# A change to a kernel

A Trainium2 kernel in Tile. Each change is traced through the code before it is run; then its result is given, and at the end why.

## The inputs

From the reference program:

~~~python
D_MODEL = 1024
BATCH = 1
SEQ = 256
DEPTH = 2
N_META = 16
D_CONV = 512
CONV_A_WIDTH = 3
DN_HEADS = 4
DN_HEAD_DIM = 128
DN_DIM = DN_HEADS * DN_HEAD_DIM
DN_CONV_WIDTH = 4
DN_CHUNK = 64
D_MIX = D_CONV + DN_DIM
IN_DIM = 3 * D_CONV + 4 * DN_DIM + 2 * DN_HEADS
SWA_HEADS = 16
SWA_KV_HEADS = 4
SWA_HEAD_DIM = 64
SWA_WINDOW = 128
SWA_BLOCK = 128
D_FF = 2816
FFN_CONV_WIDTH = 3
EPS = 1e-6
N_EVEN = (DEPTH + 1) // 2
N_ODD = DEPTH // 2
N_HEADS = 16
HEAD_DIM = D_MODEL // N_HEADS
D_FF_2 = 4 * D_MODEL
N_MIXERS = 2
N_A_LAYERS = (DEPTH + 1) // 2
N_B_LAYERS = DEPTH // 2
NUM_BUCKETS = 32
MAX_DISTANCE = 128
MOBA_BLOCK = 256
MOBA_TOPK = 3
MOBA_Q_CHUNK = 64
DSA_Q_LORA = 256
DSA_KV_LORA = 256
IDX_HEADS = 8
IDX_DIM = 64
DSA_TOPK_MAX = 256
DSA_Q_CHUNK = 128
DSA_IN_DIM = DSA_Q_LORA + DSA_KV_LORA + IDX_DIM + IDX_HEADS
NEG = -1e30
_drawn_inputs = setup_inputs
def setup_inputs(seed=0):
    out = dict(first_inputs(seed))
    for name, value in second_inputs(seed + 1).items():
        if name != "x":
            out[name + "_2"] = value
    return out
def setup_inputs(seed=0):
    import zlib
    import numpy as np
    out = dict(_drawn_inputs(seed))
    spreads = {}
    factors = {'swa_q_norm_w': 5.555,
     'swa_k_norm_w': 5.458,
     'swa_sinks': 8.0,
     'dsa_g_q_2': 3.002,
     'dsa_g_kv_2': 4.969}
    for name, (base, spread) in spreads.items():
        noise = np.random.default_rng([zlib.crc32(name.encode()), seed]).standard_normal(out[name].shape)
        drawn = base * np.exp(spread * noise) if base else spread * noise
        out[name] = __import__('jax').numpy.asarray(drawn.astype(out[name].dtype))
    for name, factor in factors.items():
        out[name] = (out[name] * factor).astype(out[name].dtype)
    return out
~~~

## The kernel

This version passes the check below. Parts that the changes do not touch are left out, as marked.

~~~python
import math
from contextlib import ExitStack
import concourse.bass as bass
import concourse.tile as tile
from concourse import mybir
from concourse._compat import with_exitstack
F32 = mybir.dt.float32
F32R = mybir.dt.float32r
BF16 = mybir.dt.bfloat16
I32 = mybir.dt.int32
AF = mybir.ActivationFunctionType
OP = mybir.AluOpType
AX = mybir.AxisListType
P = 128
D = 1024
NB = D // P
SEQ = 256
META = 16
T1 = META + SEQ
FF1 = 2816
NF1 = FF1 // P
FF2 = 4096
NF2 = FF2 // P
# ... lines 24 to 29 stand in the diff
    at = 0
    for name, n in sizes:
        table[name] = (at, n)
        at += n
    return at
N_SMALL = _columns(SMALL, [
    ("g", 72), ("wba", 64), ("wix", 64), ("a_log", 4), ("dt_bias", 4), ("conv_a", 12), ("dn_conv", 48),
    ("ffn_conv", 132), ("dn_norm", 1), ("qn", 1), ("kn", 1), ("gq", 2), ("gkv", 2), ("sinks", 16),
    ("smeta", 8), ("rel", 16),
])
N_CONST = _columns(CONST, [
# ... lines 41 to 47 stand in the diff
@with_exitstack
def kernel_body(
    ctx: ExitStack,
    tc: tile.TileContext,
    xT: bass.AP,
    small: bass.AP,
    const: bass.AP,
    w_mix: bass.AP,
    w_mix_out: bass.AP,
    swa_wq: bass.AP,
    swa_wk: bass.AP,
    swa_wv: bass.AP,
# ... lines 60 to 74 left out
):
    nc = tc.nc
    act = nc.scalar.activation
    keep = ctx.enter_context(tc.tile_pool(name="keep", bufs=1))
    wraw = ctx.enter_context(tc.tile_pool(name="wraw", bufs=3))
    wsplit = ctx.enter_context(tc.tile_pool(name="wsplit", bufs=3))
    work = ctx.enter_context(tc.tile_pool(name="work", bufs=3))
    tiny = ctx.enter_context(tc.tile_pool(name="tiny", bufs=4))
# ... lines 83 to 85 left out
    ps_st = ctx.enter_context(tc.tile_pool(name="ps_st", bufs=1, space=bass.MemoryType.PSUM))
# ... lines 87 to 91 left out
    xgh = keep.tile([P, NB, T1], F32R, name="xgh")
    xgl = keep.tile([P, NB, T1], F32R, name="xgl")
    ones = keep.tile([P, P], F32, name="ones")
    nc.gpsimd.memset(ones, 1.0)
    def S(name, *shape):
        a, n = SMALL[name]
        ap = sm[:, a:a + n]
        if len(shape) == 2:
            return ap.rearrange("p (a b) -> p a b", b=shape[1])
        if len(shape) == 3:
            return ap.rearrange("p (a b c) -> p a b c", b=shape[1], c=shape[2])
        return ap
    def load_const(pool, first, last):
        a, e = CONST[first][0], sum(CONST[last])
        t = pool.tile([P, e - a], F32, name=f"const_{first}")
        nc.scalar.dma_start(t, const[:, a:e])
        return lambda name: t[:, CONST[name][0] - a:sum(CONST[name]) - a]
    C = load_const(keep, "ident", "blk2")
    ident, blk2 = C("ident"), C("blk2")
    def mm_tile(name="mm"):
        return ps_mm.tile([P, 512], F32, name=name, tag="mm")
    def at_tile(name="at"):
        return ps_at.tile([P, 512], F32, name=name, tag="at")
# ... lines 115 to 122 left out
    def split(h, l, src):
        act(h, src, AF.Copy)
        nc.vector.tensor_sub(l, src, h.bitcast(F32))
    def linear(src, n_out, rhs, consume, T, step=0):
        nk = src.shape[0] // P
        kb = min(nk, 8)
        step = step or 2048 // kb // P * P
        for c in range(0, n_out * P, step):
            w = min(step, n_out * P - c)
            if nk == kb:
                h, l = load_w(src[:, c:c + w], kb, w)
                for m in range(w // P):
                    ps = mm_tile()
                    mm3(ps[:, :T], h, l, m, rhs, 0, kb, nk)
                    consume(c // P + m, ps[:, :T])
                continue
            pss = [mm_tile() for _ in range(w // P)]
            for k0 in range(0, nk, kb):
                kn = min(kb, nk - k0)
                h, l = load_w(src[k0 * P:(k0 + kn) * P, c:c + w], kn, w)
                for m in range(w // P):
                    mm3(pss[m][:, :T], h, l, m, rhs, k0, kn, nk)
                    if k0 + kn == nk:
                        consume(c // P + m, pss[m][:, :T])
# ... lines 147 to 152 left out
    def linear_tok(src, lhs, blocks, consume):
        nk = src.shape[0] // P
        step = 256
        wide = 2048 // nk // step * step
        for c0 in range(0, src.shape[1], wide):
            w = min(wide, src.shape[1] - c0)
            h, l = load_w(src[:, c0:c0 + w], nk, w)
            for c in range(0, w, step):
                for b in blocks:
                    ps = mm_tile()
                    rows = None
                    for k in range(nk):
                        xh, xl = lhs(k, b)
                        rows = xh.shape[1]
                        wh, wl = h[:, k, c:c + step], l[:, k, c:c + step]
                        for i, (x_, w_) in enumerate(((xh, wh), (xl, wh), (xh, wl))):
                            nc.tensor.matmul(ps[:rows, :step], x_, w_, start=(k == 0 and i == 0),
                                             stop=(k == nk - 1 and i == 2))
                    consume(b, c0 + c, ps[:rows, :step])
    def starts(T):
        return [0, P] if T == SEQ else [0, T - SEQ, T - P]
    def bcast_rows(dst_ps, col, T):
        for b, s in enumerate(starts(T)):
            n = (T - SEQ) if (T != SEQ and b == 0) else P
            nc.tensor.transpose(dst_ps[:, s:s + n], col(b, n), ident[:n, :n])
    class Norm:
# ... lines 179 to 181 left out
        def block(self, n):
            T = self.T
            src = xs[:, n, self.off:]
# ... lines 185 to 187 left out
            else:
                sq = work.tile([P, T1], F32, name="n_sq", tag="n_sq", bufs=2)
                act(sq[:, :T], src, AF.Square)
                nc.gpsimd.tensor_add(self.acc[:, :T], self.acc[:, :T], sq[:, :T])
            act(xgh[:, n, :T], src, AF.Copy, scale=g)
            nc.vector.scalar_tensor_tensor(xgl[:, n, :T], src, g, xgh[:, n, :T].bitcast(F32),
                                           op0=OP.mult, op1=OP.subtract)
        def finish(self):
            T = self.T
            st_ = starts(T)
            st = ps_st.tile([P, 512], F32, name="n_st", tag="st")
            for b, s in enumerate(st_):
                nc.tensor.matmul(st[:, b:b + 1], self.acc[:, s:s + P], ones[:, 0:1], start=True, stop=True)
            self.col = rsqrt_cols(st[:, :len(st_)], len(st_), 1.0 / D)
            ps = at_tile("n_bc")
# ... lines 203 to 210 stand in the diff
        for _ in range(3):
            nc.vector.tensor_mul(t, y, y)
            nc.vector.scalar_tensor_tensor(t, t, -0.5, a, op0=OP.mult, op1=OP.mult)
            nc.vector.scalar_tensor_tensor(y, t, 1.5, y, op0=OP.add, op1=OP.mult)
        return y
    def rhs_x(off=0, T=None):
        def f(k):
            e = T1 if T is None else off + T
            return xgh[:, k, off:e], xgl[:, k, off:e]
        return f
    def conv(dst, src, taps, T):
        n = len(taps)
        nc.vector.tensor_scalar(dst, src[:, n - 1:n - 1 + T], taps[n - 1], None, op0=OP.mult)
        for i in range(n - 2, -1, -1):
            nc.vector.scalar_tensor_tensor(dst, src[:, i:i + T], taps[i], dst, op0=OP.mult, op1=OP.add)
    def residual(norm, off, rb=None, x_off=0):
        T = T1 - x_off
        def consume(n, ps):
            dst = xs[:, n, x_off:]
            if rb is None:
                nc.vector.tensor_add(dst, dst, ps)
            else:
                t = work.tile([P, T1], F32, name="res", tag="res", bufs=2)
                nc.vector.tensor_mul(t[:, :T], ps, rb)
                nc.vector.tensor_add(dst, dst, t[:, :T])
            norm.block(n)
        return consume
    def even_mixer(norm, nxt):
        with ExitStack() as cx:
            pool = cx.enter_context(tc.tile_pool(name="em", bufs=1))
            em2 = cx.enter_context(tc.tile_pool(name="em2", bufs=2))
            C = load_const(pool, "tri", "lvl")
# ... lines 243 to 345 left out
                def consume(m, ps):
                    m += m0
                    t = em2.tile([P, 3 + T1], F32, name="cpad", tag="cpad")
                    nc.gpsimd.memset(t[:, 0:3], 0.0)
                    nc.vector.tensor_mul(t[:, 3:], ps, norm.rb)
                    cv = em2.tile([P, T1], F32, name="cv", tag="cv")
                    conv(cv, t, [dn_conv[:, m, i:i + 1] for i in range(4)], T1)
                    act(qkv[:, m], cv, AF.Silu)
# ... lines 354 to 424 left out
                Pm = em2.tile([P, nh, P], F32, name="Pm", tag=f"Pm{c}", bufs=1)
# ... lines 426 to 480 left out
                a = at_tile("oT")
# ... lines 482 to 500 left out
            a = at_tile("s0")
# ... lines 502 to 504 left out
            a = at_tile("om")
# ... lines 506 to 573 left out
    def conv_ffn(layer, norm, off, x_off, nxt):
# ... lines 575 to 578 left out
        with ExitStack() as cx:
            pool = cx.enter_context(tc.tile_pool(name=f"ff{layer}", bufs=1))
            p2 = cx.enter_context(tc.tile_pool(name=f"ff{layer}b", bufs=3))
            hh = pool.tile([P, NF1, Tv], F32R, name="hh")
            hl = pool.tile([P, NF1, Tv], F32R, name="hl")
            for c in range(0, NF1, 2):
                sg = {}
                def gate(m, ps):
# ... lines 587 to 589 left out
                    nc.vector.tensor_mul(t[:, pad:pad + Tg], ps, norm.rb[:, :Tg])
                    cv = p2.tile([P, T1], F32, name="fc", tag="fc")
                    conv(cv[:, :Tv], t, [taps[:, layer, c + m, i:i + 1] for i in range(3)], Tv)
                    sg[m] = p2.tile([P, T1], F32, name="fs", tag="fs")
                    act(sg[m][:, :Tv], cv[:, :Tv], AF.Silu)
                def val(m, ps):
                    t = p2.tile([P, T1], F32, name="fv", tag="fv")
                    nc.vector.tensor_mul(t[:, :Tv], ps, sg[m][:, :Tv])
                    split(hh[:, c + m], hl[:, c + m], t[:, :Tv])
                up = ffn_up[layer]
                linear(up[:, c * P:c * P + 256], 2, rhs_x(0, Tg), gate, Tg)
                linear(up[:, FF1 + c * P:FF1 + c * P + 256], 2, rhs_x(vo, Tv), val, Tv)
# ... lines 602 to 695 stand in the diff
                act(se, se, AF.Exp)
# ... lines 697 to 775 stand in the diff
        C = load_const(pool, "hot", "e32")
        lhs = pool.tile([33, 16], F32, name="rel33")
        nc.vector.tensor_add(lhs, S("rel")[0:33], C("e32")[0:33])
        ps = ps_st.tile([P, 512], F32, name="bv", tag="st")
        nc.tensor.matmul(ps[0:16, 0:383], lhs, C("hot")[0:33, 0:383], start=True, stop=True)
        bv = pool.tile([16, 383], F32, name="bvs")
        act(bv, ps[0:16, 0:383], AF.Copy, scale=-1.0)
        skew = dram.tile([16, P, 384], F32, name="skew")
# ... lines 784 to 793 stand in the diff
            a = at_tile("sc")
            q_ = qT[half * 64:(half + 1) * 64, h // 2]
            k_ = kT[half * 64:(half + 1) * 64, h // 2]
# ... lines 797 to 837 stand in the diff
            p2 = cx.enter_context(tc.tile_pool(name="mo2", bufs=2))
            qT = pool.tile([P, NB, SEQ], F32, name="qT")
            kT = pool.tile([P, NB, SEQ], F32, name="kT")
            V = pool.tile([P, 2, D], F32, name="V")
            oh = pool.tile([P, NB, SEQ], F32R, name="oh")
            ol = pool.tile([P, NB, SEQ], F32R, name="ol")
            rb = norm.rb[:, :SEQ]
            for c in range(4):
                linear(moba_qkv[:, c * 256:c * 256 + 256], 2, rhs_x(0, SEQ),
                       lambda m, ps: nc.vector.scalar_tensor_tensor(qT[:, c * 2 + m], ps, -0.125, rb,
                                                                    op0=OP.mult, op1=OP.mult), SEQ)
                linear(moba_qkv[:, D + c * 256:D + c * 256 + 256], 2, rhs_x(0, SEQ),
                       lambda m, ps: nc.vector.tensor_mul(kT[:, c * 2 + m], ps, rb), SEQ)
                linear_tok(moba_qkv[:, 2 * D + c * 256:2 * D + c * 256 + 256],
# ... lines 852 to 858 stand in the diff
        with ExitStack() as cx:
            pool = cx.enter_context(tc.tile_pool(name="ds", bufs=1))
            p2 = cx.enter_context(tc.tile_pool(name="ds2", bufs=2))
            rb = norm.rb[:, :SEQ]
            C = load_const(pool, "causal", "causal")
            early = pool.tile([P, 8, SEQ], F32, name="early", tag="oh")
            cs, qi = early[:, 0:4], early[:, 4:8]
# ... lines 866 to 868 left out
            st = {}
            def c_block(m0, gname):
                def consume(m, ps):
                    i = m0 + m
                    nc.vector.tensor_mul(cs[:, i], ps, rb)
                    sq = work.tile([P, T1], F32, name="csq", tag="n_sq", bufs=2)
                    act(sq[:, :SEQ], cs[:, i], AF.Square)
                    if m == 0:
                        st[m0] = p2.tile([P, SEQ], F32, name="cacc", tag="xb", bufs=3)
                        nc.gpsimd.tensor_copy(st[m0], sq[:, :SEQ])
                        return
                    nc.gpsimd.tensor_add(st[m0], st[m0], sq[:, :SEQ])
                    t = ps_st.tile([P, 512], F32, name="cst", tag="st")
                    for b in range(2):
                        nc.tensor.matmul(t[:, b:b + 1], st[m0][:, b * P:(b + 1) * P], ones[:, 0:1],
                                         start=True, stop=True)
                    r = rsqrt_cols(t[:, 0:2], 2, 1.0 / 256)
                    a = at_tile("cbc")
                    bcast_rows(a, lambda b, n: r[:, b:b + 1].to_broadcast([P, P]), SEQ)
                    for j in range(2):
                        nc.vector.scalar_tensor_tensor(cs[:, m0 + j], cs[:, m0 + j], S(gname)[:, j:j + 1],
                                                       a[:, :SEQ], op0=OP.mult, op1=OP.mult)
                        split(ch[:, m0 + j], cl[:, m0 + j], cs[:, m0 + j])
# ... lines 892 to 899 left out
            for b in range(2):
                for k in range(NB):
                    s = META + b * P
                    nc.tensor.matmul(wpv[:, b], xs[:, k, s:s + P], wg[:, k], start=(k == 0), stop=(k == NB - 1))
            wi = pool.tile([P, 2, 8], F32, name="wi")
            nc.vector.tensor_mul(wi, wpv, norm.col[:, 0:2, None].to_broadcast([P, 2, 8]))
            nc.vector.tensor_scalar(wi, wi, 8.0 ** -0.5 * 64.0 ** -0.5, None, op0=OP.mult)
            rq = lambda k: (ch[:, k], cl[:, k])
            rkv = lambda k: (ch[:, 2 + k], cl[:, 2 + k])
            linear(dsa_qi, 4, rq, lambda m, ps: act(qi[:, m], ps, AF.Copy), SEQ)
            sc = pool.tile([P, 384], F32, name="scr")
            spans = ((0, P), (P, 3 * P))
            for h in range(8):
                half = h % 2
                a = at_tile("isc")
                q_ = qi[half * 64:(half + 1) * 64, h // 2]
# ... lines 916 to 922 stand in the diff
                    nc.vector.scalar_tensor_tensor(sc[:, s:e], r[:, s:e], wi[:, t, h:h + 1], prev[:, s:e],
                                                   op0=OP.mult, op1=OP.add)
            for i in range(8):
                for s, e in spans:
                    m8 = tiny.tile([P, 8], F32, name="m8", tag="m8")
                    nc.vector.max(m8, sc[:, s:e])
                    nc.vector.match_replace(sc[:, s:e], m8, sc[:, s:e], -3.0 * BIG)
            sel = pool.tile([P, 384], F32, name="sel")
            nc.vector.tensor_scalar(sel, sc, -2.0 * BIG, BIG, op0=OP.is_gt, op1=OP.mult)
            qT = pool.tile([P, NB, SEQ], F32, name="qT")
            kT = pool.tile([P, NB, SEQ], F32, name="kT")
            V = pool.tile([P, 2, D], F32, name="V")
            linear(dsa_uq, NB, rq, lambda m, ps: act(qT[:, m], ps, AF.Copy, scale=-0.125), SEQ)
            linear(dsa_uk, NB, rkv, lambda m, ps: act(kT[:, m], ps, AF.Copy), SEQ)
            linear_tok(dsa_uv, lambda k, b: (ch[:, 2 + k, b * P:(b + 1) * P], cl[:, 2 + k, b * P:(b + 1) * P]),
                       range(2), lambda b, c, ps: act(V[:, b, c:c + 256], ps, AF.Copy))
            def extra(h):
                t = p2.tile([P, 384], F32, name="xb", tag="xb", bufs=3)
                nc.gpsimd.tensor_add(t[:, 0:P], nbias[:, h, P:], sel[:, 0:P])
                nc.gpsimd.tensor_add(t[:, P:], nbias[:, h], sel[:, P:])
                return t[:, 0:P], t[:, P:]
# ... lines 944 to 950 stand in the diff
        with ExitStack() as cx:
            pool = cx.enter_context(tc.tile_pool(name=f"ml{layer}", bufs=1))
            p2 = cx.enter_context(tc.tile_pool(name=f"ml{layer}b", bufs=3))
            hh = pool.tile([P, NF2, SEQ], F32R, name="hh")
            hl = pool.tile([P, NF2, SEQ], F32R, name="hl")
            def up(m, ps):
                r = p2.tile([P, SEQ], F32, name="mr", tag="mr")
                nc.vector.scalar_tensor_tensor(r, ps, 0.0, norm.rb[:, :SEQ], op0=OP.max, op1=OP.mult)
                t = p2.tile([P, SEQ], F32, name="mt", tag="mt")
                act(t, r, AF.Square)
                split(hh[:, m], hl[:, m], t)
            linear(mlp_up[layer], NF2, rhs_x(0, SEQ), up, SEQ)
            linear(mlp_down[layer], NB, lambda k: (hh[:, k], hl[:, k]), residual(nxt, 0, None, META), SEQ)
            nxt.finish()
    class Final(Norm):
        def block(self, n):
            src = xs[:, n, META:]
            if n == 0:
                act(self.acc[:, :SEQ], src, AF.Square)
            else:
                sq = work.tile([P, T1], F32, name="n_sq", tag="n_sq", bufs=2)
# ... lines 972 to 981 left out
    with tc.tile_pool(name="start", bufs=1) as p0:
# ... lines 983 to 1009 left out
    late2 = ctx.enter_context(tc.tile_pool(name="late2", bufs=1))
    nbias = late2.tile([P, 16, 256], F32, name="nbias")
    with tc.tile_pool(name="bias", bufs=1) as bpool:
# ... lines 1013 to 1031 left out
def _constants():
# ... lines 1033 to 1035 left out
    def put(name, val):
        s, n = CONST[name]
        a[:val.shape[0], s:s + n] = val
    same = i[:, None] // 32 == i[None, :] // 32
# ... lines 1040 to 1044 left out
    put("rep", (i[:META, None] == i[None, :] % 32))
    put("hmask", i[:, None] // 32 == np.arange(4)[None, :])
    put("blk2", i[:, None] // 64 == np.arange(2)[None, :])
    pair = (i[:, None] % 2 == 1) & (i[None, :] == i[:, None] - 1)
    put("pair", -1.0 * pair[:, 0::2])
    put("pairT", -1.0 * pair.T[:, 1::2])
    lv = []
    for l in range(1, LEVELS):
        b = 1 << l
        cols = i[(i // b) % 2 == 0]
        lv.append(i[:, None] // b == cols[None, :] // b + 1)
    put("lvl", np.concatenate(lv, 1))
    own = np.where(le.T, 0.0, BIG)
# ... lines 1058 to 1063 stand in the diff
    n = np.maximum(d, 0)
    large = 16 + (np.log(np.maximum(n, 1).astype(np.float32) / 16) / math.log(8.0) * 16).astype(np.int32)
    bucket = np.where(n < 16, n, np.minimum(large, 31))
    hot = np.zeros((33, 384))
    hot[:32, :383] = (np.arange(32)[:, None] == bucket[None, :]) & (d >= 0)[None, :]
    hot[32, :383] = np.where(d < 0, -BIG, 0.0)
    put("hot", hot)
    e32 = np.zeros((33, 16))
    e32[32] = 1.0
    put("e32", e32)
    full = np.zeros((P, P))
    put("causal", np.concatenate([-own, full, -own], 1))
    return a
def _layout(inp):
# ... lines 1078 to 1085 left out
    row = lambda v: np.broadcast_to(v[None, :], (P, v.shape[0]))
# ... lines 1087 to 1091 left out
    parts = dict(
# ... lines 1093 to 1098 left out
        qn=np.concatenate([f("swa_q_norm_w")[0]] * 2)[:, None],
        kn=np.concatenate([f("swa_k_norm_w")[0]] * 2)[:, None],
# ... lines 1101 to 1120 left out
def kernel(**inputs):
# ... lines 1122 to 1128 left out
    for name, a in _layout(inputs).items():
        a = _np.ascontiguousarray(a)
        arrays[f"in_{name}_dram"] = a
        args.append(nc.dram_tensor(f"in_{name}_dram", a.shape, _mybir.dt.from_np(a.dtype), kind="ExternalInput").ap())
    args.append(nc.dram_tensor("out_0_dram", (D, SEQ), _mybir.dt.float32, kind="ExternalOutput").ap())
# ... lines 1134 to 1137 left out
~~~

## The check

Each version is built for the chip and then run in the instruction-level simulator with its race detector on. The run must end, and the outputs must be finite and agree with the reference within bounds. A version can fail by a data race, a semaphore race, a deadlock, NaN or inf, wrong values, a read of memory that it has not written, or a refusal by the build. The simulator fills memory that was never written with NaN and refuses most reads of bytes that still belong to an earlier tile. Tile gives a tile its slot at its first write; tiles of one tag take their slots in the order in which the code first writes them, while other ready work may be reordered; a deadlock over slots is found when the kernel is built. The race detector takes semaphore waits and drains, with what follows from them, as order. Queue order serves between TensorE's matmuls and transposes, except in the row-tile case below; on another engine it does not order a compute instruction's write after an earlier compute instruction's read, whatever the distance. It also counts as data races, when nothing orders them, two engines on one PSUM bank and 32-partition quadrant, reads included; two matmuls from different row tiles of one tiling mode into one bank and quadrant; and two Pool instructions in which different Q7 cores both read or both write the same 16 partitions, the cores being counted from each operand's start partition. A wait on an engine's compute instruction covers its earlier compute instructions. Most reads of SBUF or PSUM bytes last written under another tensor's name are refused, padding included.

## Change 1, to the kernel above

~~~diff
--- before.py
+++ after.py
@@ -24,6 +24,7 @@
 EPS = 1e-6
 BIG = 1e30
 LEVELS = 7
+CAUSAL = ((0, P), (P, 3 * P))
 SMALL = {}
 CONST = {}
 def _columns(table, sizes):
@@ -41,7 +42,7 @@
     ("ident", 128), ("blk2", 2),
     ("tri", 128), ("triM", 128), ("blkM", 128), ("rep", 128), ("hmask", 4), ("pair", 64), ("pairT", 64),
     ("lvl", 64 * (LEVELS - 1)),
-    ("swa", 416), ("smm", 16),
+    ("swa", 416), ("smm", 16), ("vmh", 2),
     ("hot", 384), ("e32", 16),
     ("causal", 384),
 ])
@@ -203,8 +204,8 @@
             bcast_rows(ps, lambda b, n: self.col[:n, b:b + 1].to_broadcast([n, P]), T)
             self.rb = work.tile([P, T1], F32, name="n_rb", tag="n_rb", bufs=2)
             nc.vector.tensor_copy(self.rb[:, :T], ps[:, :T])
-    def rsqrt_cols(src, n, scale):
-        a, y, t = (tiny.tile([P, 16], F32, name=f"rs_{c}", tag=f"rs_{c}")[:, :n] for c in "ayt")
+    def rsqrt_cols(src, n, scale, rows=P):
+        a, y, t = (tiny.tile([P, 16], F32, name=f"rs_{c}", tag=f"rs_{c}")[:rows, :n] for c in "ayt")
         nc.vector.tensor_scalar(a, src, scale, EPS, op0=OP.mult, op1=OP.add)
         nc.vector.tensor_scalar(t.bitcast(I32), a.bitcast(I32), 1, None, op0=OP.logical_shift_right)
         nc.vector.tensor_scalar(y.bitcast(I32), t.bitcast(I32), -1.0, float(0x5F3759DF), op0=OP.mult, op1=OP.add)
@@ -602,94 +603,137 @@
             linear(ffn_down[layer], NB, lambda k: (hh[:, k], hl[:, k]),
                    residual(nxt, x_off, norm.rb[:, vo:Tg], x_off), Tv)
             nxt.finish()
-    def out_transposed(oh, ol, o_tok, m0, t0):
-        a = at_tile("oT")
-        for m in range(2):
-            for t in range(2):
-                nc.tensor.transpose(a[:, (m * 2 + t) * P:(m * 2 + t + 1) * P], o_tok[:, t, m * P:(m + 1) * P], ident)
+    def weigh(p2, L, rd, spans, first, vblocks, oh, ol, m0, t0):
+        for g in range(4):
+            for t, (s, e) in enumerate(spans):
+                nc.vector.tensor_scalar(L[:, g, s:e], L[:, g, s:e], rd[:, t * 4 + g:t * 4 + g + 1], None, op0=OP.mult)
+        PT = []
+        for g in range(4):
+            a = at_tile("pT")
+            (s0, e0), (s1, e1) = spans
+            for i, s in enumerate((s0, s1, s1 + P)):
+                nc.tensor.transpose(a[:, i * P:(i + 1) * P], L[:, g, s:s + P], ident)
+            pt = p2.tile([P, 384], F32, name="pt", tag="pt", bufs=4)
+            if g % 2:
+                act(pt, a[:, :384], AF.Copy)
+            else:
+                nc.vector.tensor_copy(pt, a[:, :384])
+            PT.append(pt)
+        o = at_tile("pv")
+        for pr in range(2):
+            c = pr * SEQ
+            if first:
+                first(o[:, c:c + SEQ], pr)
+            for b, (q0, w) in enumerate(((0, SEQ), (P, P))):
+                for half in range(2):
+                    nc.tensor.matmul(o[half * 64:(half + 1) * 64, c + q0:c + SEQ], vblocks(pr * 2 + half, b),
+                                     PT[pr * 2 + half][:, b * SEQ:b * SEQ + w],
+                                     start=(b == 0 and not first), stop=(b == 1))
         dst = slice(t0, t0 + SEQ)
-        split(oh[:, m0:m0 + 2, dst], ol[:, m0:m0 + 2, dst], a.rearrange("p (m i) -> p m i", i=SEQ))
+        split(oh[:, m0:m0 + 2, dst], ol[:, m0:m0 + 2, dst], o.rearrange("p (m i) -> p m i", i=SEQ))
     def swa_mixer(norm, nxt):
         with ExitStack() as cx:
             pool = cx.enter_context(tc.tile_pool(name="sw", bufs=1))
             p2 = cx.enter_context(tc.tile_pool(name="sw2", bufs=2))
-            C = load_const(pool, "swa", "smm")
+            C = load_const(pool, "swa", "vmh")
             kT = pool.tile([P, 2, 2, T1], F32, name="kT")
-            qT = pool.tile([P, NB, T1], F32, name="qT")
-            V = pool.tile([P, 3, 256], F32, name="V")
-            qw = pool.tile([P, 1], F32, name="qw")
-            nc.vector.tensor_scalar(qw, S("qn"), -0.125, None, op0=OP.mult)
+            qT = pool.tile([P, NB, 2 + SEQ], F32, name="qT")
+            V = pool.tile([P, 2, 256], F32, name="V")
+            M0 = META - 2
+            kw = pool.tile([P, 1], F32, name="kw")
+            nc.vector.scalar_tensor_tensor(kw, S("qn"), -0.125, S("kn"), op0=OP.mult, op1=OP.mult)
             nsink = pool.tile([P, 16], F32, name="nsink")
             nc.vector.tensor_scalar(nsink, S("sinks"), -1.0, None, op0=OP.mult)
             nsm = pool.tile([P, 8], F32, name="nsm")
             nc.vector.tensor_scalar(nsm, S("smeta"), -1.0, None, op0=OP.mult)
-            def normed(src, base, w, put):
-                pend = []
-                def consume(m, ps):
-                    s_ = p2.tile([P, T1], F32, name="hs", tag="hs", bufs=4)
-                    nc.vector.tensor_mul(s_, ps, norm.rb)
-                    sq = work.tile([P, T1], F32, name="hsq", tag="n_sq", bufs=2)
-                    act(sq, s_, AF.Square)
-                    if not pend:
-                        pend.append(ps_st.tile([P, 512], F32, name="hst", tag="st"))
-                    i = len(pend) - 1
-                    for b, s in enumerate(starts(T1)):
-                        nc.tensor.matmul(pend[0][:, b * 4 + i * 2:b * 4 + i * 2 + 2], sq[:, s:s + P], blk2,
-                                         start=True, stop=True)
-                    pend.append((m, s_))
-                    if len(pend) == 3:
-                        r = rsqrt_cols(pend[0][:, 0:12], 12, 1.0 / 64)
-                        rx = p2.tile([P, 3, 2, P], F32, name="rx", tag="rx")
-                        act(rx.rearrange("p b i (h d) -> p (b i h) d", d=64),
-                            r[:, 0:12, None].to_broadcast([P, 12, 64]), AF.Copy)
-                        for i, (mm, ss) in enumerate(pend[1:]):
-                            ps2 = at_tile("hbc")
-                            bcast_rows(ps2, lambda b, n: rx[:n, b, i], T1)
-                            put(mm, ss, ps2[:, :T1])
-                        pend.clear()
-                return consume
-            def put_k(m, s_, b_):
-                w = S("kn")
-                nc.vector.scalar_tensor_tensor(kT[:, 0, m], s_, w, b_, op0=OP.mult, op1=OP.mult)
-                nc.vector.scalar_tensor_tensor(kT[0:64, 1, m], s_[64:128], w[64:128], b_[64:128],
-                                               op0=OP.mult, op1=OP.mult)
-                nc.vector.scalar_tensor_tensor(kT[64:128, 1, m], s_[0:64], w[0:64], b_[0:64],
-                                               op0=OP.mult, op1=OP.mult)
-            def put_q(m, s_, b_):
-                nc.vector.scalar_tensor_tensor(qT[:, m], s_, qw, b_, op0=OP.mult, op1=OP.mult)
-            linear(swa_wk, 2, rhs_x(), normed(None, 0, None, put_k), T1)
-            tb = [(0, META), (META, P), (META + P, P)]
-            linear_tok(swa_wv, lambda k, b: (xgh[:, k, tb[b][0]:tb[b][0] + tb[b][1]],
-                                             xgl[:, k, tb[b][0]:tb[b][0] + tb[b][1]]), range(3),
-                       lambda b, c, ps: act(V[:tb[b][1], b, c:c + 256], ps, AF.Copy,
-                                            scale=norm.col[:tb[b][1], b:b + 1]))
+            r2 = pool.tile([P, 2], F32, name="r2")
+            nc.vector.tensor_mul(r2, norm.col[:, 1:3], norm.col[:, 1:3])
+            ks, kst = [], ps_st.tile([P, 512], F32, name="kst", tag="st")
+            def k_block(m, ps):
+                s_ = p2.tile([P, T1], F32, name="ks", tag="ks")
+                nc.vector.tensor_mul(s_, ps, norm.rb)
+                sq = work.tile([P, T1], F32, name="ksq", tag="n_sq", bufs=2)
+                act(sq, s_, AF.Square)
+                for b, s in enumerate(starts(T1)):
+                    nc.tensor.matmul(kst[:, b * 4 + m * 2:b * 4 + m * 2 + 2], sq[:, s:s + P], blk2,
+                                     start=True, stop=True)
+                ks.append(s_)
+            linear(swa_wk, 2, rhs_x(), k_block, T1)
+            vT = pool.tile([P, 2, T1], F32, name="vT")
+            linear(swa_wv, 2, rhs_x(), lambda m, ps: nc.vector.tensor_mul(vT[:, m], ps, norm.rb), T1)
+            kr = rsqrt_cols(kst[:, 0:12], 12, 1.0 / 64)
+            kx = pool.tile([P, 3, 2, P], F32, name="kx")
+            act(kx.rearrange("p b m (h d) -> p (b m h) d", d=64), kr[:, 0:12, None].to_broadcast([P, 12, 64]), AF.Copy)
+            for m, s_ in enumerate(ks):
+                a = at_tile("kbc")
+                bcast_rows(a, lambda b, n: kx[:n, b, m], T1)
+                nc.vector.scalar_tensor_tensor(kT[:, 0, m], s_, kw, a[:, :T1], op0=OP.mult, op1=OP.mult)
+                for d_, s0 in ((0, 64), (64, 0)):
+                    act(kT[d_:d_ + 64, 1, m], kT[s0:s0 + 64, 0, m], AF.Copy)
+            a = at_tile("vt")
+            for b in range(2):
+                for m in range(2):
+                    nc.tensor.transpose(a[:, b * 256 + m * P:b * 256 + (m + 1) * P],
+                                        vT[:, m, META + b * P:META + (b + 1) * P], ident)
+            act(V.rearrange("p b d -> p (b d)"), a, AF.Copy)
+            vm4 = pool.tile([P, 2, 4, META], F32, name="vm4")
+            nc.gpsimd.tensor_copy(vm4, vT[:, :, None, 0:META].to_broadcast([P, 2, 4, META]))
+            a = at_tile("vmt")
+            for m in range(2):
+                nc.tensor.transpose(a[0:64, m * P:(m + 1) * P], vm4[:, m].rearrange("p a b -> p (a b)"), ident)
+            Vm = pool.tile([META, 256], F32, name="Vm")
+            act(Vm, a[0:META, 0:256], AF.Copy)
+            VmB = pool.tile([64, 4, 2, 64], F32, name="VmB")
+            nc.vector.tensor_mul(VmB, a[0:64, 0:256].rearrange("p (k d) -> p k d", d=64)[:, :, None]
+                                 .to_broadcast([64, 4, 2, 64]),
+                                 C("vmh")[0:64, None, :, None].to_broadcast([64, 4, 2, 64]))
             oh = pool.tile([P, NB, 2 + SEQ], F32R, name="oh")
             ol = pool.tile([P, NB, 2 + SEQ], F32R, name="ol")
             mask = C("swa")
             def key(kv, half):
                 return kT[half * 64:(half + 1) * 64, 0 if kv % 2 == half else 1, kv // 2]
-            def group(kv):
+            def queries(kv):
+                st = ps_st.tile([P, 512], F32, name="qst", tag="st")
+                def consume(m, ps):
+                    act(qT[:, kv * 2 + m], ps, AF.Copy)
+                    sq = work.tile([P, T1], F32, name="qsq", tag="n_sq", bufs=2)
+                    act(sq[:, :SEQ], ps[:, 2:], AF.Square)
+                    for t in range(2):
+                        nc.tensor.matmul(st[:, t * 4 + m * 2:t * 4 + m * 2 + 2], sq[:, t * P:(t + 1) * P], blk2,
+                                         start=True, stop=True)
+                linear(swa_wq[:, kv * 256:(kv + 1) * 256], 2, rhs_x(M0), consume, 2 + SEQ)
+                ss = tiny.tile([P, 8], F32, name="qss", tag="qss")
+                nc.vector.tensor_mul(ss.rearrange("p (t g) -> p t g", g=4),
+                                     st[:, 0:8].rearrange("p (t g) -> p t g", g=4),
+                                     r2[:, :, None].to_broadcast([P, 2, 4]))
+                r = rsqrt_cols(ss, 8, 1.0 / 64)
+                f = tiny.tile([P, 8], F32, name="qf", tag="qf")
+                nc.vector.tensor_mul(f.rearrange("p (t g) -> p t g", g=4), r.rearrange("p (t g) -> p t g", g=4),
+                                     norm.col[:, 1:3, None].to_broadcast([P, 2, 4]))
+                return f
+            def scores(kv, f):
+                L = p2.tile([P, 4, 416], F32, name="L", tag="L")
                 nm = tiny.tile([P, 8], F32, name="nm", tag="nm")
                 sums = tiny.tile([P, 8], F32, name="sums", tag="sums")
-                Ps = []
                 for g in range(4):
                     h = kv * 4 + g
                     half = h % 2
                     a = at_tile("sc")
                     k_ = key(kv, half)
                     q_ = qT[half * 64:(half + 1) * 64, h // 2]
-                    nc.tensor.matmul(a[:, 0:144], q_[:, META:META + P], k_[:, 0:144], start=True, stop=True)
-                    nc.tensor.matmul(a[:, 144:416], q_[:, META + P:], k_, start=True, stop=True)
-                    L = p2.tile([P, 416], F32, name="L", tag="L", bufs=6)
+                    nc.tensor.matmul(a[:, 0:144], q_[:, 2:2 + P], k_[:, 0:144], start=True, stop=True)
+                    nc.tensor.matmul(a[:, 144:416], q_[:, 2 + P:], k_, start=True, stop=True)
                     for t, (s, e) in enumerate(((0, 144), (144, 416))):
                         i = t * 4 + g
-                        nc.vector.tensor_tensor_reduce(L[:, s:e], a[:, s:e], mask[:, s:e], 1.0, nsink[:, h:h + 1],
-                                                       op0=OP.add, op1=OP.min, accum_out=nm[:, i:i + 1])
+                        nc.vector.tensor_tensor_reduce(L[:, g, s:e], a[:, s:e], mask[:, s:e], f[:, i:i + 1],
+                                                       nsink[:, h:h + 1], op0=OP.add, op1=OP.min,
+                                                       accum_out=nm[:, i:i + 1])
                     for t, (s, e) in enumerate(((0, 144), (144, 416))):
                         i = t * 4 + g
-                        act(L[:, s:e], L[:, s:e], AF.Exp, bias=nm[:, i:i + 1], scale=-1.0,
+                        act(L[:, g, s:e], L[:, g, s:e], AF.Exp, bias=nm[:, i:i + 1], scale=-1.0,
                             accum_out=sums[:, i:i + 1])
-                    Ps.append(L)
+                return L, nm, sums
+            def mix(kv, L, nm, sums):
                 se = tiny.tile([P, 8], F32, name="se", tag="se")
                 nmv, sev = (t.rearrange("p (t g) -> p t g", g=4) for t in (nm, se))
                 nc.vector.tensor_sub(sev, nmv, nsink[:, None, kv * 4:kv * 4 + 4].to_broadcast([P, 2, 4]))
@@ -697,79 +741,82 @@
                 nc.vector.tensor_add(sums, sums, se)
                 rd = tiny.tile([P, 8], F32, name="rd", tag="rd")
                 nc.vector.reciprocal(rd, sums)
-                o_tok = p2.tile([P, 2, 256], F32, name="o_tok", tag="o_tok")
-                vk = V[:, :, kv * 64:(kv + 1) * 64]
-                for t, base, blocks in ((0, 0, 2), (1, 144, 3)):
-                    PT = []
-                    for b in range(blocks):
-                        a = at_tile("pT")
-                        s = base + (0, META, META + P)[b]
-                        n = META if b == 0 else P
-                        for g in range(4):
-                            nc.tensor.transpose(a[:n, g * P:(g + 1) * P], Ps[g][:, s:s + n], ident)
-                        pt = p2.tile([P, 4, P], F32, name="pt", tag="pt", bufs=4)
-                        if b == 2:
-                            act(pt[:n].rearrange("p g i -> p (g i)"), a[:n], AF.Copy)
-                        else:
-                            nc.vector.tensor_copy(pt[:n].rearrange("p g i -> p (g i)"), a[:n])
-                        PT.append((pt, n))
-                    o = at_tile("pv")
-                    for g in range(4):
-                        for b, (pt, n) in enumerate(PT):
-                            nc.tensor.matmul(o[:, g * 64:(g + 1) * 64], pt[:n, g], vk[:n, b], start=(b == 0),
-                                             stop=(b == blocks - 1))
-                    nc.vector.tensor_mul(o_tok[:, t].rearrange("p (g d) -> p g d", d=64),
-                                         o[:, 0:256].rearrange("p (g d) -> p g d", d=64),
-                                         rd[:, t * 4:t * 4 + 4, None].to_broadcast([P, 4, 64]))
-                out_transposed(oh, ol, o_tok, kv * 2, 2)
+                Pm = p2.tile([P, 2, 4, META], F32, name="Pm", tag="Pm")
+                for t, s in enumerate((0, 144)):
+                    nc.vector.tensor_mul(Pm[:, t], L[:, :, s:s + META],
+                                         rd[:, t * 4:t * 4 + 4, None].to_broadcast([P, 4, META]))
+                a = at_tile("pmT")
+                for t in range(2):
+                    nc.tensor.transpose(a[0:64, t * P:(t + 1) * P], Pm[:, t].rearrange("p g j -> p (g j)"), ident)
+                pmt = p2.tile([64, SEQ], F32, name="pmt", tag="pmt")
+                act(pmt, a[0:64, 0:SEQ], AF.Copy)
+                def first(o, pr):
+                    r = slice(pr * 32, pr * 32 + 32)
+                    nc.tensor.matmul(o, VmB[r, kv].rearrange("p a d -> p (a d)"), pmt[r], start=True, stop=False)
+                weigh(p2, L, rd, ((META, 144), (144 + META, 416)), first,
+                      lambda g, b: V[:, b, kv * 64:(kv + 1) * 64], oh, ol, kv * 2, 2)
+            def meta():
+                qm = pool.tile([P, NB, 2], F32, name="qm")
+                nc.vector.tensor_mul(qm, qT[:, :, 0:2], norm.rb[:, None, M0:META].to_broadcast([P, NB, 2]))
+                sqm = pool.tile([P, NB, 2], F32, name="sqm")
+                nc.vector.tensor_mul(sqm, qm, qm)
+                qm, sqm = (t.rearrange("p m i -> p (m i)") for t in (qm, sqm))
+                st = ps_st.tile([P, 512], F32, name="mst", tag="st")
+                for kv in range(4):
+                    nc.tensor.matmul(st[0:4, kv * 2:kv * 2 + 2], sqm[:, kv * 4:kv * 4 + 4], blk2, start=True, stop=True)
+                fm = rsqrt_cols(st[0:4, 0:8], 8, 1.0 / 64, 4)
+                Lm = pool.tile([4, 4, 2, META], F32, name="Lm")
+                for half in range(2):
+                    a = at_tile("ms")
+                    for kv in range(4):
+                        nc.tensor.matmul(a[0:4, kv * META:(kv + 1) * META],
+                                         qm[half * 64:(half + 1) * 64, kv * 4:kv * 4 + 4],
+                                         key(kv, half)[:, 0:META], start=True, stop=True)
+                    nc.vector.tensor_mul(Lm[:, :, half], a[0:4, 0:64].rearrange("p (k j) -> p k j", j=META),
+                                         fm.rearrange("p (k h) -> p k h", h=2)[:, :, half:half + 1]
+                                         .to_broadcast([4, 4, META]))
+                Lv = Lm.rearrange("p k h j -> p (k h) j")
+                nc.vector.tensor_add(Lv, Lv, C("smm")[0:4, None, :].to_broadcast([4, 8, META]))
+                nmm = pool.tile([4, 8], F32, name="nmm")
+                nc.vector.tensor_reduce(nmm, Lv, axis=AX.X, op=OP.min)
+                nc.vector.tensor_tensor(nmm, nmm, nsm[0:4], op=OP.min)
+                nc.vector.tensor_sub(Lv, Lv, nmm[:, :, None].to_broadcast([4, 8, META]))
+                act(Lv, Lv, AF.Exp, scale=-1.0)
+                dnm = pool.tile([4, 8], F32, name="dnm")
+                nc.vector.tensor_reduce(dnm, Lv, axis=AX.X, op=OP.add)
+                esm = pool.tile([4, 8], F32, name="esm")
+                nc.vector.tensor_sub(esm, nmm, nsm[0:4])
+                act(esm, esm, AF.Exp)
+                nc.vector.tensor_add(dnm, dnm, esm)
+                rdm = pool.tile([4, 8], F32, name="rdm")
+                nc.vector.reciprocal(rdm, dnm)
+                a = at_tile("mpT")
+                for i in range(8):
+                    nc.tensor.transpose(a[0:META, i * 4:i * 4 + 4], Lv[:, i], ident[0:4, 0:4])
+                pm = pool.tile([META, 8, 4], F32, name="pm")
+                nc.vector.tensor_copy(pm.rearrange("p a b -> p (a b)"), a[0:META, 0:32])
+                a = at_tile("mpv")
+                for kv in range(4):
+                    for half in range(2):
+                        i = kv * 2 + half
+                        nc.tensor.matmul(a[0:4, i * 64:(i + 1) * 64], pm[:, i], Vm[:, kv * 64:(kv + 1) * 64],
+                                         start=True, stop=True)
+                om = pool.tile([4, 8, 64], F32, name="om")
+                nc.vector.tensor_mul(om, a[0:4].rearrange("p (a d) -> p a d", d=64),
+                                     rdm[:, :, None].to_broadcast([4, 8, 64]))
+                a = at_tile("moT")
+                for kv in range(4):
+                    nc.tensor.transpose(a[:, kv * 4:kv * 4 + 4],
+                                        om[:, kv * 2:kv * 2 + 2].rearrange("p a d -> p (a d)"), ident[0:4, 0:4])
+                split(oh[:, :, 0:2], ol[:, :, 0:2], a[:, 0:16].rearrange("p (m i) -> p m i", i=2))
+            f = queries(0)
             for kv in range(4):
-                linear(swa_wq[:, kv * 256:(kv + 1) * 256], 2, rhs_x(),
-                       normed(None, 0, None, lambda m, s_, b_, kv=kv: put_q(kv * 2 + m, s_, b_)), T1)
-                group(kv)
-            qm = pool.tile([P, 16], F32, name="qm")
-            nc.gpsimd.tensor_copy(qm.rearrange("p (m i) -> p m i", i=2), qT[:, :, META - 2:META])
-            Lm = pool.tile([4, 4, 2, META], F32, name="Lm")
-            for half in range(2):
-                a = at_tile("ms")
-                for kv in range(4):
-                    nc.tensor.matmul(a[0:4, kv * META:(kv + 1) * META],
-                                     qm[half * 64:(half + 1) * 64, kv * 4:kv * 4 + 4],
-                                     key(kv, half)[:, 0:META], start=True, stop=True)
-                nc.vector.tensor_add(Lm[:, :, half], a[0:4, 0:64].rearrange("p (k j) -> p k j", j=META),
-                                     C("smm")[0:4, None, :].to_broadcast([4, 4, META]))
-            Lv = Lm.rearrange("p k h j -> p (k h) j")
-            nmm = pool.tile([4, 8], F32, name="nmm")
-            nc.vector.tensor_reduce(nmm, Lv, axis=AX.X, op=OP.min)
-            nc.vector.tensor_tensor(nmm, nmm, nsm[0:4], op=OP.min)
-            nc.vector.tensor_sub(Lv, Lv, nmm[:, :, None].to_broadcast([4, 8, META]))
-            act(Lv, Lv, AF.Exp, scale=-1.0)
-            dnm = pool.tile([4, 8], F32, name="dnm")
-            nc.vector.tensor_reduce(dnm, Lv, axis=AX.X, op=OP.add)
-            esm = pool.tile([4, 8], F32, name="esm")
-            nc.vector.tensor_sub(esm, nmm, nsm[0:4])
-            act(esm, esm, AF.Exp)
-            nc.vector.tensor_add(dnm, dnm, esm)
-            rdm = pool.tile([4, 8], F32, name="rdm")
-            nc.vector.reciprocal(rdm, dnm)
-            a = at_tile("mpT")
-            for i in range(8):
-                nc.tensor.transpose(a[0:META, i * 4:i * 4 + 4], Lv[:, i], ident[0:4, 0:4])
-            pm = pool.tile([META, 8, 4], F32, name="pm")
-            nc.vector.tensor_copy(pm.rearrange("p a b -> p (a b)"), a[0:META, 0:32])
-            a = at_tile("mpv")
-            for kv in range(4):
-                for half in range(2):
-                    i = kv * 2 + half
-                    nc.tensor.matmul(a[0:4, i * 64:(i + 1) * 64], pm[:, i], V[0:META, 0, kv * 64:(kv + 1) * 64],
-                                     start=True, stop=True)
-            om = pool.tile([4, 8, 64], F32, name="om")
-            nc.vector.tensor_mul(om, a[0:4].rearrange("p (a d) -> p a d", d=64),
-                                 rdm[:, :, None].to_broadcast([4, 8, 64]))
-            a = at_tile("moT")
-            for kv in range(4):
-                nc.tensor.transpose(a[:, kv * 4:kv * 4 + 4],
-                                    om[:, kv * 2:kv * 2 + 2].rearrange("p a d -> p (a d)"), ident[0:4, 0:4])
-            split(oh[:, :, 0:2], ol[:, :, 0:2], a[:, 0:16].rearrange("p (m i) -> p m i", i=2))
+                S_ = scores(kv, f)
+                if kv < 3:
+                    f = queries(kv + 1)
+                else:
+                    meta()
+                mix(kv, *S_)
             linear(swa_wo, NB, lambda k: (oh[:, k], ol[:, k]), residual(nxt, 0, None, META - 2), 2 + SEQ)
             nxt.finish()
     def build_bias(pool):
@@ -784,10 +831,10 @@
         nc.scalar.dma_start(skew[:, :, 0:383], bv[:, None, :].to_broadcast([16, P, 383]))
         win = bass.AP(tensor=skew.tensor, offset=skew.offset + 127, ap=[[383, P], [P * 384, 16], [1, 256]])
         nc.scalar.dma_start(nbias, win)
-    def causal_group(p2, c, qT, kT, V, oh, ol, extra):
+    def causal_scores(p2, c, qT, kT, extra):
         nm = tiny.tile([P, 8], F32, name="nm", tag="nm")
         sums = tiny.tile([P, 8], F32, name="sums", tag="sums")
-        Ps = []
+        L = p2.tile([P, 4, 384], F32, name="L", tag="L")
         for g in range(4):
             h = c * 4 + g
             half = h % 2
@@ -797,41 +844,18 @@
             nc.tensor.matmul(a[:, 0:P], q_[:, 0:P], k_[:, 0:P], start=True, stop=True)
             nc.tensor.matmul(a[:, P:3 * P], q_[:, P:], k_, start=True, stop=True)
             add = extra(h)
-            L = p2.tile([P, 384], F32, name="L", tag="L", bufs=5)
-            for t, (s, e) in enumerate(((0, P), (P, 3 * P))):
+            for t, (s, e) in enumerate(CAUSAL):
                 i = t * 4 + g
-                nc.vector.tensor_tensor_reduce(L[:, s:e], a[:, s:e], add[t], 1.0, 3.0e38,
+                nc.vector.tensor_tensor_reduce(L[:, g, s:e], a[:, s:e], add[t], 1.0, 3.0e38,
                                                op0=OP.add, op1=OP.min, accum_out=nm[:, i:i + 1])
-            for t, (s, e) in enumerate(((0, P), (P, 3 * P))):
+            for t, (s, e) in enumerate(CAUSAL):
                 i = t * 4 + g
-                act(L[:, s:e], L[:, s:e], AF.Exp, bias=nm[:, i:i + 1], scale=-1.0, accum_out=sums[:, i:i + 1])
-            Ps.append(L)
+                act(L[:, g, s:e], L[:, g, s:e], AF.Exp, bias=nm[:, i:i + 1], scale=-1.0, accum_out=sums[:, i:i + 1])
+        return L, sums
+    def causal_mix(p2, c, V, oh, ol, L, sums):
         rd = tiny.tile([P, 8], F32, name="rd", tag="rd")
         nc.vector.reciprocal(rd, sums)
-        o_tok = p2.tile([P, 2, 256], F32, name="o_tok", tag="o_tok")
-        for t, base, blocks in ((0, 0, 1), (1, P, 2)):
-            PT = []
-            for b in range(blocks):
-                a = at_tile("pT")
-                s = base + b * P
-                for g in range(4):
-                    nc.tensor.transpose(a[:, g * P:(g + 1) * P], Ps[g][:, s:s + P], ident)
-                pt = p2.tile([P, 4, P], F32, name="pt", tag="pt", bufs=4)
-                if b == 1:
-                    act(pt.rearrange("p g i -> p (g i)"), a, AF.Copy)
-                else:
-                    nc.vector.tensor_copy(pt.rearrange("p g i -> p (g i)"), a)
-                PT.append(pt)
-            o = at_tile("pv")
-            for g in range(4):
-                h = c * 4 + g
-                for b, pt in enumerate(PT):
-                    nc.tensor.matmul(o[:, g * 64:(g + 1) * 64], pt[:, g], V[:, b, h * 64:(h + 1) * 64],
-                                     start=(b == 0), stop=(b == blocks - 1))
-            nc.vector.tensor_mul(o_tok[:, t].rearrange("p (g d) -> p g d", d=64),
-                                 o[:, 0:256].rearrange("p (g d) -> p g d", d=64),
-                                 rd[:, t * 4:t * 4 + 4, None].to_broadcast([P, 4, 64]))
-        out_transposed(oh, ol, o_tok, c * 2, 0)
+        weigh(p2, L, rd, CAUSAL, None, lambda g, b: V[:, b, (c * 4 + g) * 64:(c * 4 + g + 1) * 64], oh, ol, c * 2, 0)
     def moba_mixer(norm, nxt):
         with ExitStack() as cx:
             pool = cx.enter_context(tc.tile_pool(name="mo", bufs=1))
@@ -852,7 +876,8 @@
                            lambda k, b: (xgh[:, k, b * P:(b + 1) * P], xgl[:, k, b * P:(b + 1) * P]), range(2),
                            lambda b, cc, ps: act(V[:, b, c * 256 + cc:c * 256 + cc + 256], ps, AF.Copy,
                                                  scale=norm.col[:, b:b + 1]))
-                causal_group(p2, c, qT, kT, V, oh, ol, lambda h: (nbias[:, h, P:], nbias[:, h]))
+                S_ = causal_scores(p2, c, qT, kT, lambda h: (nbias[:, h, P:], nbias[:, h]))
+                causal_mix(p2, c, V, oh, ol, *S_)
             linear(moba_o, NB, lambda k: (oh[:, k], ol[:, k]), residual(nxt, 0, None, META), SEQ)
             nxt.finish()
     def dsa_mixer(norm, nxt):
@@ -916,7 +941,7 @@
                 k_ = ki[half * 64:(half + 1) * 64]
                 nc.tensor.matmul(a[:, 0:P], q_[:, 0:P], k_[:, 0:P], start=True, stop=True)
                 nc.tensor.matmul(a[:, P:3 * P], q_[:, P:], k_, start=True, stop=True)
-                r = p2.tile([P, 384], F32, name="irl", tag="L", bufs=5)
+                r = p2.tile([P, 384], F32, name="irl", tag="irl", bufs=3)
                 act(r, a[:, :384], AF.Relu)
                 for t, (s, e) in enumerate(spans):
                     prev = sc if h else C("causal")
@@ -944,7 +969,8 @@
             oh = pool.tile([P, NB, SEQ], F32R, name="oh", tag="oh")
             ol = pool.tile([P, NB, SEQ], F32R, name="ol")
             for c in range(4):
-                causal_group(p2, c, qT, kT, V, oh, ol, extra)
+                S_ = causal_scores(p2, c, qT, kT, extra)
+                causal_mix(p2, c, V, oh, ol, *S_)
             linear(dsa_o, NB, lambda k: (oh[:, k], ol[:, k]), residual(nxt, 0, None, META), SEQ)
             nxt.finish()
     def mlp(layer, norm, nxt):
@@ -1058,6 +1084,7 @@
     prev = np.where(le.T, BIG, 0.0)
     zero = np.zeros((P, META))
     put("swa", np.concatenate([zero, own, zero, prev, own], 1))
+    put("vmh", i[:64, None] // META % 2 == np.arange(2)[None, :])
     r = np.arange(4)
     put("smm", np.where(np.arange(META)[None, :] <= META - 2 + r[:, None] % 2, 0.0, BIG))
     d = 255 - np.arange(383)
~~~

### Trace

1. Hunks in order.
 - `CAUSAL` constant; new const column group `("vmh", 2)` and its `put`.
 - `rsqrt_cols` gains `rows`.
 - `out_transposed` is replaced by `weigh`: tiles `pT`/`pv` (PSUM tag "at"), `pt` [P,384] bufs 4, in-place scaling of `L`.
 - `swa_mixer`: raw queries in `qT` [P,8,258], factor `f`, keys via `kx`, values via `vT`, `V`, `Vm`, `VmB`; order becomes scores, next queries, mix; `meta()` moves before the last mix.
 - `causal_group` splits into scores and mix, `L` becomes [P,4,384] bufs 2.
 - DSA `irl` gets its own tag, bufs 3.

2. Constants. `load_const(pool, "swa", "vmh")` spans swa 416, smm 16, vmh 2, so 434 columns, adjacent in the table. `put("vmh", i[:64, None] // META % 2 == ...)` fills rows 0..63, and the code reads `C("vmh")[0:64...]`. Row 0..15 gives half 0, 16..31 half 1, 32..47 half 0. Defined before use.

3. Keys. `kst` gets columns b*4+m*2..+2 for b=0,1,2 and m=0,1: twelve columns, all read by `kr`. `kx` flattens (b m h) in the same order. `bcast_rows` takes n=16, 128, 128 at 0, 16, 144. `kw` holds qn*kn*-0.125; both weights are the 64-vector twice, so the half swap by `act(kT[d_:d_+64, 1, m], kT[s0:s0+64, 0, m])` carries the right weight. ScalarE starts are 0 and 64. Both halves are written.

4. Values. `a` "vt" takes b*256+m*128, that is 0,128,256,384: one bank, copied to `V` [P,2,256]. `vm4[:, m]` is [128,64]; its transpose has partition a*16+j and column m*128+d, which equals kv*64+d. `Vm` takes rows 0..15. `VmB` reads the bank on VectorE after ScalarE read it; Tile orders two engines on one bank. `VmB` input patterns have three free dims; the one PSUM tensor input is within what the Trainium skill's PSUM page allows a VectorE instruction.

5. Queries. `rhs_x(M0)` gives columns 14..271, 258 wide. `ps[:, 2:]` is 256 wide. `st` columns t*4+m*2+half equal t*4+g, range 0..7. `norm.col[:, 1:3]` holds tokens 16.. and 144.., matching partitions of query tiles 0 and 1. Sum times col squared, rsqrt, times col: the full normalising factor. `q_[:, 2:2+P]` and `q_[:, 2+P:]` are both 128 wide.

6. Does the scalar `f[:, i:i+1]` break the mask? If it multiplies `a` before the add, the mask stays 1e30; if it multiplies the sum, it becomes 1e30*f with f positive and the unmasked entries are the same. Both give exp zero. It is a second pointer scalar beside `nsink`, both fp32, as the engine's shared scalar dtype needs. Whether the builder takes an AP in that position is not printed; that leaves some risk.

7. Slots of `rs_y`, tag in `tiny`, bufs 4. `norm.col` is one such tile and is now read through `queries(3)`. The y tiles are: norm.col, kr, q0, q1, q2, q3, fm, and last the next norm's col from `nxt.finish()`. Would the fifth need norm.col's slot while `f` of `queries(2)` needs both? Under strict rotation, yes: a cycle. Slots come from a free pool, however: kr's y is free once `kx` is written, q0's once its `f` is written. norm.col pins one of four and the rest circulate through three. No cycle on that allocation.

8. Other slots. `st` has one buffer: kst is read before `queries(0)` writes; each qst is consumed into `ss` before the next; mst comes after `queries(3)`. `ks` holds two in two. `L` bufs 2, one live per group, two at overlap. `pt` holds four in four and frees at the pv matmuls, which need no fifth. `f`, `nm`, `sums` have two or fewer live in four.

9. `weigh` by hand, SWA. Spans (16,144), (160,416): transposes start at 16, 160, 288. pt columns 0..127 are keys 0 × queries 0, 128..255 keys 0 × queries 1, 256..383 keys 1 × queries 1. b=0 reads 0..255 into c..c+255; b=1 reads 256..383 into c+128..c+255. Causal spans give 0, 128, 256, same layout. Output half h of pair pr lands in block kv*2+pr, partitions half*64: head kv*4+pr*2+half. Correct for `oh`.

10. Accumulation flags. With `first`, pr=0 sets start over four quadrants, then four adding matmuls. pr=1 start clears the bank's bits, but pair 0 is finished. Without `first`, half 0 and half 1 start in separate quadrants and b=1 adds on bits set by b=0. No open group is cut.

11. Row tiles. `first` uses rows 0..31 for pr=0 and 32..63 for pr=1, into one bank and all quadrants: `VmB[r, kv]`, `pmt[r]`. Is this the forbidden pair? Between them stand four matmuls with K=128, another tiling mode, into the same bank. Queue order holds from row tile 0 to a full-row matmul and from that to row tile 32, so the pair is ordered through them. The Trainium skill's PSUM page forbids different row tiles at the same time; the full-array matmul separates them. Score matmuls of half 0 and 1 use separate `at` tiles, in `meta` too.

12. First blocks. Pm transposes to partition g*16+j; r for pr=1 covers 32..63, g=2,3. VmB selects half, so head g gets its own meta values. Scaled by rd once in Pm; weigh scales only columns 16..143 and 160..415. No double scaling.

13. `meta`. sqm columns kv*4..+3 give four rows; fm is [4,8] with kv*2+half. Each row is 2*m+i, mask by r%2. `norm.rb[:, None, 14:16]` are tokens 14, 15. Output to `oh[:, :, 0:2]`, disjoint from t0=2 writes.

14. Space. SWA shrinks in p2 (32768 to 24704) against about 7.4 KB more in pool. DSA: before L 7680, o_tok 4096, pt 8192 = 19968; after L 12288, pt 6144, irl 4608 = 23040, +3072 bytes. The rest of the total has tiles in omitted lines, so it cannot be formed; DSA is the fullest stage, and some risk stays.

15. Weighing. No certain fault follows. The riskiest new access is the `first` matmul of pr=1 on row tile 32 in the shared bank, closed by the K=128 matmuls between. Next come the pinned `rs_y` slot, the pointer scale and DSA space. The forecast is a pass.

Verdict before the run: it passes the check (chance of passing: 66 in 100).

### Result

The version failed with a data race.

~~~text
PsumBankConflict: PSUM bank conflict (core 0): PE WRITE(pv_4940) and the earlier PE WRITE(pv_4940) both use PSUM bank 4, partitions 0-31, and nothing orders them: the earlier instruction is PE instruction #3086 and engine PE is only synchronized with PE instructions through #3065. PSUM collision: two Tensor Engine matmuls from different row tiles (stationary operands at SBUF partitions 0 and 32, tiling mode 32x128) write the same PSUM bank quadrant (partitions 0-127 and 0-127) without ordering. The PE array runs different row tiles of one tiling mode concurrently; on trn2 this is NRT error 1004 (PSUM_COLLISION) at 4 or more fp32 columns per matmul and silently wrong sums at 1-2 columns.
Prior Instruction I-4941 :  PE Matmult wait:S[Activation_49]>=271 out=[dt.float32@pv_4940_set:[[512, 128], [1, 256]]] in=[dt.float32@pmt_4906_set:[[256, 32], [1, 256]], dt.float32@VmB_4687_set:[[512, 32], [1, 128]]] start_tensor_calc=True stop_tensor_calc=False tile_size=(32, 128) tile_position=(0, 0) 
Current Instruction I-4946 :  PE Matmult out=[dt.float32@pv_4940_set+256:[[512, 128], [1, 256]]] in=[dt.float32@pmt_4906_set+8192:[[256, 32], [1, 256]], dt.float32@VmB_4687_set+16384:[[512, 32], [1, 128]]] start_tensor_calc=True stop_tensor_calc=False tile_size=(32, 128) tile_position=(32, 0) 
~~~

## Trying a fix

The message sets matmul I-4946 against the earlier I-4941. Both write `pv_4940` in bank 4 over all partitions in mode 32x128, from row tiles 32 and 0. They are the two calls of `first` in `weigh`: `r = slice(pr * 32, pr * 32 + 32)` selects rows 0..31 of `pmt` and `VmB` for pair 0 and rows 32..63 for pair 1. PE is synchronized with itself only through #3065, before #3086. Step 11 trusted the four K=128 matmuls between them, but queue order through those is no wait. A repair must put both calls on one row tile. Transposing each pair's 32 columns to partitions 0..31 does so within one `pv` tile. Rows 0..31 of `VmB` serve both pairs, since its mask depends only on row // 16 % 2.

~~~diff
--- before.py
+++ after.py
@@ -747,11 +747,14 @@
                                          rd[:, t * 4:t * 4 + 4, None].to_broadcast([P, 4, META]))
                 a = at_tile("pmT")
-                for t in range(2):
-                    nc.tensor.transpose(a[0:64, t * P:(t + 1) * P], Pm[:, t].rearrange("p g j -> p (g j)"), ident)
-                pmt = p2.tile([64, SEQ], F32, name="pmt", tag="pmt")
-                act(pmt, a[0:64, 0:SEQ], AF.Copy)
+                for pr in range(2):
+                    for t in range(2):
+                        s = pr * SEQ + t * P
+                        nc.tensor.transpose(a[0:32, s:s + P],
+                                            Pm[:, t, pr * 2:pr * 2 + 2].rearrange("p g j -> p (g j)"), ident)
+                pmt = p2.tile([32, 2 * SEQ], F32, name="pmt", tag="pmt", bufs=1)
+                act(pmt, a[0:32], AF.Copy)
                 def first(o, pr):
-                    r = slice(pr * 32, pr * 32 + 32)
-                    nc.tensor.matmul(o, VmB[r, kv].rearrange("p a d -> p (a d)"), pmt[r], start=True, stop=False)
+                    nc.tensor.matmul(o, VmB[0:32, kv].rearrange("p a d -> p (a d)"),
+                                     pmt[:, pr * SEQ:(pr + 1) * SEQ], start=True, stop=False)
                 weigh(p2, L, rd, ((META, 144), (144 + META, 416)), first,
                       lambda g, b: V[:, b, kv * 64:(kv + 1) * 64], oh, ol, kv * 2, 2)
~~~

Both `first` matmuls now use row tile 0, so queue order serves between them. The four transposes fill 512 columns, exactly one bank. One `pmt` slot of 2048 bytes replaces two of 1024, so space stays equal; its reuse waits only for the earlier group's two `first` matmuls, which need no later `pmt`. The other half-row matmuls printed use separate PSUM tiles. Untested numbers after this point, in the query factor, `meta` and the causal stages, remain the main risk. Chance of passing: 84 in 100.

The patched version passed the check.

The run confirms that one row tile for both `first` matmuls removes the conflict; the patched version was not run on a chip. This cures the fault. "A repair must put both calls on one row tile" is too strong: a covering wait or a second bank would also do. With `bufs=1`, the next group's copy into `pmt` can no longer overlap these two matmuls. No run tested `bufs=1` alone. Rows 32..63 of `VmB` are now unused.

## Why change 1 failed

The check lets queue order serve between TensorE's matmuls and transposes, "except in the row-tile case below": two matmuls from different row tiles of one tiling mode into one bank and quadrant. Disjoint columns of one bank do not lift that rule. Before the change, every matmul into a `pv` tile took operands that start at partition 0 (`pt[:n, g]` and `vk[:n, b]` in `swa_mixer`, `pt[:, g]` and rows of `V` in `causal_group`), so no second row tile wrote there.

The Trainium skill's PSUM page gives different row tiles in one bank at once as a real collision. Whether the K=128 matmuls between keep this pair apart on a chip stays open; not run.

The trace in hindsight. Step 11 went wrong. It found the exact pair, then closed it with "the full-array matmul separates them", a rule of its own. The check takes semaphore waits and drains as order across row tiles, and the PSUM page leaves the synchronization to software. Nor are the matmuls between full-array: each contracts 128 rows but writes only the 64 partitions of `o[half * 64:(half + 1) * 64, ...]`.

The printed code was enough to see the danger: partition starts 0 and 32, one `pv` tile, and between the pair only matmuls whose operands, `PT` and `V`, depend in code order on nothing the PE issues after the first of the pair, so in that order no wait for them covers that write. Tile may reorder ready work, so the message settles it for the schedule that was built: PE is synchronized with itself only through #3065, before #3086. Step 15 repeated the closing reason while naming this the riskiest access.

The `rs_y` slots, the scale operand and the DSA space of steps 6, 7 and 14 are unchanged in the patched version, and it passed.

To carry over. When a change slices the contraction rows of matmuls at different start partitions (here 0 and 32), so that they fall on different row tiles of one tiling mode, and sends them to one PSUM bank and quadrant, look for a semaphore wait or drain between them. Matmuls of another tiling mode queued in between do not count as that order for this checker.
